# A change to a kernel

A Trainium2 kernel in Tile. Each change is traced through the code before it is run; then its result is given, and at the end why.

## The inputs

From the reference program:

~~~python
D_MODEL = 2048
BATCH = 1
SEQ = 256
DEPTH = 1
D_MLSTM = D_MODEL // 2
N_MLSTM_HEADS = 4
DV_HEAD = D_MLSTM // N_MLSTM_HEADS
DQK_HEAD = DV_HEAD // 2
D_QK = N_MLSTM_HEADS * DQK_HEAD
MLSTM_CHUNK = 128
CONV_WIDTH = 4
D_GMLP = D_MODEL - D_MLSTM
N_GMLP_GROUPS = 8
GMLP_GROUP = D_GMLP // N_GMLP_GROUPS
SPATIAL_CHUNK = 128
D_FF = 5632
N_SUBLAYERS = 3
N_MOD = 3
EPS = 1e-6
D_IN = 2 * D_QK + 2 * D_MLSTM + 2 * N_MLSTM_HEADS + 2 * D_GMLP
SPLITS = tuple(np.cumsum([D_QK, D_QK, D_MLSTM, D_MLSTM, N_MLSTM_HEADS, N_MLSTM_HEADS, D_GMLP])[:].tolist())
kernel_name = "hymba_style_mlstm_gmlp_macaron_adaln"
_first_inputs = setup_inputs
_narrow_inputs = setup_inputs
~~~

The reference program's inputs, by name, type and shape:

~~~text
x: float32 [1, 256, 2048]
c: float32 [1, 2048]
w_ada: float32 [1, 2048, 18432]
b_ada: float32 [1, 18432]
g_pre: float32 [1, 3, 2048]
g_post: float32 [1, 3, 2048]
w_ff_gate: float32 [1, 2, 2048, 5632]
w_ff_up: float32 [1, 2, 2048, 5632]
w_ff_down: float32 [1, 2, 5632, 2048]
w_in: float32 [1, 2048, 5128]
conv_w: float32 [1, 4, 1024]
conv_b: float32 [1, 1024]
b_igate: float32 [1, 4]
b_fgate: float32 [1, 4]
g_mhnorm: float32 [1, 4, 256]
gmlp_ln_g: float32 [1, 1024]
gmlp_ln_b: float32 [1, 1024]
w_spatial: float32 [1, 8, 128, 128]
b_spatial: float32 [1, 8, 128]
w_out: float32 [1, 2048, 2048]
~~~

## The kernel

This version passes the check below.

~~~python
from contextlib import ExitStack
import concourse.bass as bass
import concourse.tile as tile
from concourse import mybir
from concourse.masks import make_identity
from concourse._compat import with_exitstack
F32 = mybir.dt.float32
F32R = mybir.dt.float32r
AF = mybir.ActivationFunctionType
ALU = mybir.AluOpType
AX = mybir.AxisListType
P = 128
D = 2048
S = 256
NT = S // P
NK = D // P
FF = 5632
FB = 512
NBLK = FF // FB
EPS = 1e-6
H = 4
DV = 256
DM = 1024
BIG = 1.0e30
Q0, K0, V0, O0, G0, U0, GV0 = 0, 512, 1024, 2048, 3072, 3080, 4104
@with_exitstack
def tile_layer(
    ctx: ExitStack,
    tc: tile.TileContext,
    x, c, w_ada, b_ada, g_pre, g_post, w_ff_gate, w_ff_up, w_ff_down, w_in,
    conv_w, conv_b, b_igate, b_fgate, g_mhnorm, gmlp_ln_g, gmlp_ln_b,
    w_spatial, b_spatial, w_out, out,
):
    nc = tc.nc
    x, out, c = x[0], out[0], c[0]
    w_ada, b_ada, g_pre, g_post = w_ada[0], b_ada[0], g_pre[0], g_post[0]
    w_ff_gate, w_ff_up, w_ff_down = w_ff_gate[0], w_ff_up[0], w_ff_down[0]
    w_in, w_out, conv_w, conv_b = w_in[0], w_out[0], conv_w[0], conv_b[0]
    b_igate, b_fgate, g_mhnorm = b_igate[0], b_fgate[0], g_mhnorm[0]
    gmlp_ln_g, gmlp_ln_b = gmlp_ln_g[0], gmlp_ln_b[0]
    w_spatial, b_spatial = w_spatial[0], b_spatial[0]
    cpool = ctx.enter_context(tc.tile_pool(name="cpool", bufs=1))
    rawp = ctx.enter_context(tc.tile_pool(name="rawp", bufs=8))
    NW = 4
    wsp = ctx.enter_context(tc.tile_pool(name="wsp", bufs=NW))
    big = ctx.enter_context(tc.tile_pool(name="big", bufs=1))
    tp = ctx.enter_context(tc.tile_pool(name="tp", bufs=6))
    adap = ctx.enter_context(tc.tile_pool(name="adap", bufs=2))
    sm = ctx.enter_context(tc.tile_pool(name="sm", bufs=2))
    psp = ctx.enter_context(tc.tile_pool(name="psp", bufs=8, space=bass.MemoryType.PSUM))
    uid = [0]
    def nm(s):
        uid[0] += 1
        return f"{s}_{uid[0]}"
    def ps():
        return psp.tile([P, 512], F32, tag="ps", name=nm("ps"))
    def t2(shape=(P, 512), dtype=F32):
        return tp.tile(list(shape), dtype, tag="t2", name=nm("t2"))
    def small(shape, tag):
        return sm.tile(list(shape), F32, tag=tag, name=nm(tag))
    free_slots = list(range(9))
    class Half:
        def __init__(self, t):
            self.t = xt[:, t, :]
        def free(self):
            pass
    class Slot:
        def __init__(self, shape, dtype=F32):
            self.i = free_slots.pop(0)
            self.t = big.tile(list(shape), dtype, tag=f"s{self.i}", name=nm("big"))
        def free(self):
            free_slots.append(self.i)
    ident = cpool.tile([P, P], F32, name="ident")
    make_identity(nc, ident)
    ones = cpool.tile([P, P], F32, name="ones")
    nc.gpsimd.memset(ones, 1.0)
    onesr = cpool.tile([P, P], F32R, name="onesr")
    nc.scalar.copy(onesr, ones)
    nhalf = cpool.tile([P, 8], F32, name="nhalf")
    nc.gpsimd.memset(nhalf, -0.5)
    xt = cpool.tile([P, NT, D], F32, name="xt")
    v2r, v1r = t2((64, P)), t2((P, P))
    nc.sync.dma_start(xt[:, 0, :], x[0:P, :])
    nc.sync.dma_start(v2r[0:16], c.rearrange("(k p) -> k p", p=P))
    nc.sync.dma_start(xt[:, 1, :], x[P:2 * P, :])
    nc.sync.dma_start(v2r[16:64], g_pre.rearrange("j (k p) -> (j k) p", p=P))
    nc.sync.dma_start(v1r, b_ada[0:P * P].rearrange("(k p) -> k p", p=P))
    v1 = cpool.tile([P, P], F32, name="v1")
    v2 = cpool.tile([P, 64], F32, name="v2")
    v3 = cpool.tile([P, 48], F32, name="v3")
    cs = cpool.tile([P, NK], F32, name="cs")
    pt = ps()
    nc.tensor.transpose(pt[:, 0:64], v2r, ident[0:64, 0:64])
    nc.scalar.activation(cs, pt[:, 0:16], AF.Silu)
    nc.vector.tensor_copy(v2, pt[:, 0:64])
    pt = ps()
    nc.tensor.transpose(pt[:, 0:P], v1r, ident)
    nc.vector.tensor_copy(v1, pt[:, 0:P])
    hh = cpool.tile([P, NK, S], F32R, name="hh")
    hl = cpool.tile([P, NK, S], F32R, name="hl")
    am = cpool.tile([P, 3, NK], F32, name="am")
    bm = cpool.tile([P, 3, NK], F32, name="bm")
    gg = [None]
    last_split = [None]
    floor = [None, None]
    last_update = [None]
    def behind(ins, other):
        if other is not None:
            tc.add_manual_dep(ins.ins, other.ins.name, mybir.DependencyInfo(
                mybir.DependencyClass.NoSync, mybir.DependencyReason.DATA), reason="order")
    def ada_sums(runs, n):
        acc = adap.tile([P, 2, 512], F32, tag="acc", name=nm("acc"))
        nk = 512 // n
        for k0 in range(0, NK, nk):
            raw = rawp.tile([P, nk, 2, n], F32, tag="raw", name=nm("raw"))
            if runs[1] == runs[0] + n:
                nc.sync.dma_start(
                    raw.rearrange("p k r n -> p k (r n)"),
                    w_ada[k0 * P:(k0 + nk) * P, runs[0]:runs[0] + 2 * n].rearrange("(k p) n -> p k n", p=P))
            else:
                for r in range(2):
                    nc.sync.dma_start(
                        raw[:, :, r, :], w_ada[k0 * P:(k0 + nk) * P, runs[r]:runs[r] + n].rearrange(
                            "(k p) n -> p k n", p=P))
            yield acc
            for j in range(nk):
                k = k0 + j
                a = acc[:, :, 0:n]
                if k == 0:
                    ins = nc.vector.tensor_scalar(a, raw[:, j, :, :], cs[:, 0:1], None, op0=ALU.mult)
                else:
                    ins = nc.vector.scalar_tensor_tensor(
                        a, raw[:, j, :, :], cs[:, k:k + 1], a, op0=ALU.mult, op1=ALU.add)
                if j == 0:
                    behind(ins, last_split[0])
    def ada_cols(a, r, c0, n):
        sub, kind = r // 3, r % 3
        m0, m = c0 // P, n // P
        pa = ps()
        for i in range(m):
            nc.tensor.transpose(pa[:, i * P:(i + 1) * P], a[:, i * P:(i + 1) * P], ident)
        bias = v1[:, r * NK + m0:r * NK + m0 + m]
        dst = (bm if kind == 0 else am)[:, sub, m0:m0 + m]
        nc.vector.tensor_reduce(out=dst, in_=pa[:, 0:n].rearrange("p (m k) -> p m k", k=P), axis=AX.X, op=ALU.add)
        if kind == 0:
            nc.vector.tensor_tensor(out=dst, in0=dst, in1=bias, op=ALU.add)
        else:
            nc.vector.scalar_tensor_tensor(dst, dst, 1.0, bias, op0=ALU.add, op1=ALU.add)
            gp = v2[:, 16 + sub * NK + m0:16 + sub * NK + m0 + m]
            nc.vector.tensor_tensor(out=dst, in0=dst, in1=gp, op=ALU.mult)
    def ada_row(a, sub, c0):
        if gg[0] is None:
            gg[0] = Slot((P, D))
        br = t2((1, 512))
        nc.sync.dma_start(br, b_ada[(3 * sub + 2) * D + c0:(3 * sub + 2) * D + c0 + 512].unsqueeze(0))
        gpb = t2()
        nc.sync.dma_start(gpb, g_post[sub, c0:c0 + 512].partition_broadcast(P))
        nc.vector.tensor_tensor(out=a[0:1, :], in0=a[0:1, :], in1=br, op=ALU.add)
        ah, al = t2(dtype=F32R), t2(dtype=F32R)
        split_act(ah, al, a)
        yield
        pa = ps()
        nc.tensor.matmul(pa, onesr, ah, start=True, stop=False)
        nc.tensor.matmul(pa, onesr, al, start=False, stop=True)
        nc.vector.scalar_tensor_tensor(
            gg[0].t[:, c0:c0 + 512], pa, 0.5 if sub != 1 else 1.0, gpb, op0=ALU.mult, op1=ALU.mult)
        yield
    def ada_unit(r, half):
        c0 = half * 1024
        for acc in ada_sums((r * D + c0, r * D + c0 + 512), 512):
            yield
        for i in range(2):
            if r % 3 == 2:
                pending.append(ada_row(acc[:, i, :], r // 3, c0 + i * 512))
            else:
                later(ada_cols, acc[:, i, :], r, c0 + i * 512, 512)
    class Side:
        def __init__(self, units, n_main):
            self.gens = [ada_unit(r, half) for r, half in units]
            self.rate = 8.0 * len(units) / max(1, n_main)
            self.credit = 0.0
        def step(self):
            self.credit += self.rate
            while self.credit >= 1.0 and self.gens:
                self.credit -= 1.0
                self._one()
        def _one(self):
            while self.gens:
                try:
                    next(self.gens[0])
                    return
                except StopIteration:
                    self.gens.pop(0)
        def drain(self):
            while self.gens:
                self._one()
            flush()
    side = [None]
    pending = []
    def later(fn, *args):
        def one():
            fn(*args)
            yield
        pending.append(one())
    def pump():
        while pending:
            g = pending.pop(0)
            try:
                next(g)
            except StopIteration:
                continue
            pending.insert(0, g)
            return
    def flush():
        while pending:
            pump()
    FULL = [(0, 4, 0), (4, 4, 4), (8, 4, 8), (12, 4, 12)]
    def load_w(src, k0, c0, w):
        raw = rawp.tile([P, 2, 512], F32, tag="raw", name=nm("raw"))
        nc.sync.dma_start(
            raw[:, :, 0:w], src[k0 * P:(k0 + 2) * P, c0:c0 + w].rearrange("(k p) n -> p k n", p=P))
        return raw
    def split_w(rawv, slot, w):
        if slot is None:
            wh = wsp.tile([P, 2, 512], F32R, tag="wh", name=nm("wh"))
            wl = wsp.tile([P, 2, 512], F32R, tag="wl", name=nm("wl"))
        else:
            wh, wl = slot[:, 0], slot[:, 1]
        wh, wl = wh[:, :, 0:w], wl[:, :, 0:w]
        behind(nc.scalar.copy(wh, rawv), floor[1])
        last_split[0] = nc.vector.tensor_tensor(out=wl, in0=rawv, in1=wh.bitcast(F32), op=ALU.subtract)
        behind(last_split[0], floor[0])
        return wh, wl
    def w_tiles(src, segs, c0, slots=(), w=512):
        i = 0
        for k0, nk, at in segs:
            for half in range(nk // 2):
                raw = load_w(src, at + 2 * half, c0, w)
                wh, wl = split_w(raw[:, :, 0:w], slots[i] if i < len(slots) else None, w)
                i += 1
                for j in range(2):
                    yield k0 + half * 2 + j, wh[:, j, :], wl[:, j, :]
                pump()
                if side[0] is not None:
                    side[0].step()
    def mm3(o, lh, ll, rh, rl, start, stop):
        nc.tensor.matmul(o, lh, rh, start=start, stop=False, skip_group_check=True)
        nc.tensor.matmul(o, lh, rl, start=False, stop=False, skip_group_check=True)
        nc.tensor.matmul(o, ll, rh, start=False, stop=stop, skip_group_check=True)
    def hold(src, segs, c0, nw):
        n = sum(nk for _, nk, _ in segs) // 2
        slots = [Slot((P, 2, 2, 512), F32R) for _ in range(n - nw)]
        return list(w_tiles(src, segs, c0, [None] * min(n, nw) + [s_.t for s_ in slots])), slots
    def proj_t(src, c0, segs=FULL, banks=None, first=0):
        banks = banks or [ps(), ps()]
        last = segs[-1][0] + segs[-1][1] - 1
        for k, wh, wl in w_tiles(src, segs, c0):
            for m in range(4):
                o = banks[m // 2][:, (m % 2) * S:(m % 2 + 1) * S]
                mm3(o, wh[:, m * P:(m + 1) * P], wl[:, m * P:(m + 1) * P],
                    hh[:, k, :], hl[:, k, :], k == first and m % 2 == 0, k == last)
        return banks
    def tok_mm(k, wh, wl, t, bank):
        mm3(bank, hh[:, k, t * P:(t + 1) * P], hl[:, k, t * P:(t + 1) * P], wh, wl, k == 0, k == NK - 1)
    def proj_tok(src, c0, begun=None, w=512):
        banks, done = begun or ([ps(), ps()], 0)
        for k, wh, wl in w_tiles(src, FULL[done:], c0, w=w):
            for t in range(NT):
                tok_mm(k, wh, wl, t, banks[t][:, 0:w])
        return banks
    def split_act(dh, dl, src):
        act = nc.scalar.copy(dh, src)
        return nc.vector.tensor_tensor(out=dl, in0=src, in1=dh.bitcast(F32), op=ALU.subtract), act
    def parts():
        p = small((P, 8), "parts")
        nc.gpsimd.memset(p[:, 3:4], EPS)
        return p
    def sumsq(p, q, src):
        junk = t2()
        nc.scalar.activation(junk, src, AF.Square, scale=float(D) ** -0.5, accum_out=p[:, q + q // 3:q + q // 3 + 1])
    def rstd_of(p):
        nc.vector.tensor_reduce(out=p[:, 5:6], in_=p[:, 0:4], axis=AX.X, op=ALU.add)
        nc.vector.tensor_tensor(out=p[:, 6:7], in0=p[:, 4:5], in1=p[:, 5:6], op=ALU.add)
        r = small((P, 1), "rstd")
        nc.gpsimd.tensor_tensor(out=r, in0=p[:, 6:7], in1=nhalf[:, 0:1], op=ALU.pow)
        return r
    def modulate(sub, k0, nk, src, n0, n1, act):
        w = n1 - n0
        hp = t2()[:, 0:nk * w].rearrange("p (k s) -> p k s", s=w)
        for j in range(nk):
            a, b = am[:, sub, k0 + j:k0 + j + 1], bm[:, sub, k0 + j:k0 + j + 1]
            sv = src[:, j * w:(j + 1) * w]
            if act:
                nc.scalar.activation(hp[:, j, :], sv, AF.Identity, bias=b, scale=a)
            else:
                nc.vector.tensor_scalar(hp[:, j, :], sv, a, b, op0=ALU.mult, op1=ALU.add)
        return split_act(hh[:, k0:k0 + nk, n0:n1], hl[:, k0:k0 + nk, n0:n1], hp)
    def x_sumsq(t):
        xp = parts()
        for q in range(4):
            sumsq(xp, q, xt[:, t, q * 512:(q + 1) * 512])
        return rstd_of(xp)
    def normed(t, q, r, after=None):
        n = t2()
        behind(nc.vector.tensor_scalar(n, xt[:, t, q * 512:(q + 1) * 512], r, None, op0=ALU.mult), after)
        return n
    def to_h(sub, t, q, n):
        for i in range(0, 4, 2):
            pn = ps()
            for j in range(2):
                nc.tensor.transpose(pn[:, j * P:(j + 1) * P], n[:, (i + j) * P:(i + j + 1) * P], ident)
            ins = modulate(sub, q * 4 + i, 2, pn, t * P, (t + 1) * P, i == 2)
        return ins
    def pre_norm_q(sub, q, rs, act=False):
        modulate_q(sub, q, transposed_q(q, rs), act)
    def transposed_q(q, rs):
        ns = [normed(t, q, rs[t]) for t in range(NT)]
        pns = [ps(), ps()]
        for k in range(4):
            for t in range(NT):
                transposed_to(pns, k, t, ns[t])
        return pns
    def transposed_to(pns, k, t, n):
        nc.tensor.transpose(pns[k // 2][:, (k % 2) * S + t * P:(k % 2) * S + (t + 1) * P], n[:, k * P:(k + 1) * P], ident)
    def modulate_q(sub, q, pns, act):
        for k2 in range(2):
            modulate(sub, q * 4 + k2 * 2, 2, pns[k2], 0, S, act or k2 == 1)
    def post_norm_t(y, t, r, z, last, xin):
        z3 = z(t)
        xp = None if last else parts()
        for q in range(4):
            c0 = q * 512
            last_update[0] = nc.vector.scalar_tensor_tensor(
                xt[:, t, c0:c0 + 512], z3 if q == 3 else y[t].t[:, c0:c0 + 512], r, xin[t].t[:, c0:c0 + 512],
                op0=ALU.mult, op1=ALU.add)
            if last:
                nc.sync.dma_start(out[t * P:(t + 1) * P, c0:c0 + 512], xt[:, t, c0:c0 + 512])
            else:
                sumsq(xp, q, xt[:, t, c0:c0 + 512])
        return None if last else rstd_of(xp)
    def times_gg(y, t, q, src=None):
        ys = y[t].t[:, q * 512:(q + 1) * 512]
        z = t2() if q == 3 else ys
        nc.vector.tensor_tensor(out=z, in0=ys if src is None else src, in1=gg[0].t[:, q * 512:(q + 1) * 512], op=ALU.mult)
        return z
    def early_w(src, c0, w):
        if src is None:
            return None
        tiles = []
        for half, h in enumerate((hh, hl)):
            raw = load_w(src, 2 * half, c0, w)
            v = h[:, 8:16, :].rearrange("p (a j u) s -> p a j (u s)", a=2, j=2)
            wh, wl = split_w(raw[:, :, 0:w], v, w)
            tiles += [(2 * half + j, wh[:, j, :], wl[:, j, :]) for j in range(2)]
        return tiles
    def boundary(last_mm, evac, times_g, xin, y, yp, free, early, ahead, nxt, src=None, c0=None, w=512):
        kept = [] if nxt is None else early + list(w_tiles(src, [(4, 2 * ahead, 4)], c0, w=w))
        last_mm(0)
        evac(0)
        r = rstd_of(yp[0])
        r0 = post_norm_t(y, 0, r, times_g, nxt is None, xin)
        if nxt is None:
            last_mm(1)
            evac(1)
            r = rstd_of(yp[1])
            post_norm_t(y, 1, r, times_g, True, xin)
            return None
        if ahead == 1:
            floor[0] = last_update[0]
            kept += list(w_tiles(src, [(6, 2, 6)], c0, w=w))
        n0 = [normed(0, q, r0) for q in range(2)]
        last_mm(1)
        for s_ in free:
            s_.free()
        banks = [ps(), ps()]
        evac(1)
        r = rstd_of(yp[1])
        to_h(nxt, 0, 0, n0[0])
        to_h(nxt, 0, 1, n0[1])
        for k, wh, wl in kept:
            tok_mm(k, wh, wl, 0, banks[0][:, 0:w])
        r1 = post_norm_t(y, 1, r, times_g, False, xin)
        pq = [[ps(), ps()] for _ in range(2)]
        for q in range(2):
            n = normed(0, 2 + q, r0, last_update[0])
            for k in range(4):
                transposed_to(pq[q], k, 0, n)
        n1 = [normed(1, q, r1) for q in range(2)]
        to_h(nxt, 1, 0, n1[0])
        floor[:] = to_h(nxt, 1, 1, n1[1])
        for k, wh, wl in kept[:4]:
            tok_mm(k, wh, wl, 1, banks[1][:, 0:w])
        n = normed(1, 2, r1)
        for k in range(4):
            transposed_to(pq[0], k, 1, n)
        modulate_q(nxt, 2, pq[0], False)
        for k, wh, wl in kept[4:]:
            tok_mm(k, wh, wl, 1, banks[1][:, 0:w])
        n = normed(1, 3, r1)
        for k in range(4):
            transposed_to(pq[1], k, 1, n)
        modulate_q(nxt, 3, pq[1], False)
        for s_ in y + xin + gg:
            s_.free()
        gg[0] = None
        return banks, 2
    def swiglu_evac(g, gb, ub):
        for i in range(2):
            sg, gt = t2(), t2()
            nc.scalar.activation(sg, gb[i], AF.Silu)
            nc.vector.tensor_tensor(out=gt, in0=sg, in1=ub[i], op=ALU.mult)
            split_act(g.t[:, 0, 2 * i:2 * i + 2, :], g.t[:, 1, 2 * i:2 * i + 2, :],
                      gt.rearrange("p (k s) -> p k s", s=S))
            yield
    def swiglu_sum(gb, ub, part):
        pv = part.t.rearrange("p k s -> p (k s)")
        gts = []
        for i in range(2):
            sg, gt = t2(), t2()
            nc.vector.tensor_tensor(out=sg, in0=pv[:, i * 512:(i + 1) * 512], in1=gb[i], op=ALU.add)
            nc.scalar.activation(sg, sg, AF.Silu)
            nc.vector.tensor_tensor(out=gt, in0=pv[:, 1024 + i * 512:1024 + (i + 1) * 512], in1=ub[i], op=ALU.add)
            nc.vector.tensor_tensor(out=gt, in0=sg, in1=gt, op=ALU.mult)
            gts.append(gt)
        part.free()
        g = Slot((P, 2, 4, S), F32R)
        for i in range(2):
            split_act(g.t[:, 0, 2 * i:2 * i + 2, :], g.t[:, 1, 2 * i:2 * i + 2, :],
                      gts[i].rearrange("p (k s) -> p k s", s=S))
        return g
    def swiglu_tok(g, gb, ub):
        gts = []
        for t in range(NT):
            sg, gt = t2(), t2()
            nc.scalar.activation(sg, gb[t], AF.Silu)
            nc.vector.tensor_tensor(out=gt, in0=sg, in1=ub[t], op=ALU.mult)
            gts.append(gt)
        yield
        for i in range(2):
            pg = ps()
            for j in range(2):
                for t in range(NT):
                    m = 2 * i + j
                    nc.tensor.transpose(pg[:, j * S + t * P:j * S + (t + 1) * P], gts[t][:, m * P:(m + 1) * P], ident)
            split_act(g.t[:, 0, 2 * i:2 * i + 2, :], g.t[:, 1, 2 * i:2 * i + 2, :],
                      pg.rearrange("p (k s) -> p k s", s=S))
            yield
    def ffn(idx, supers, begun, xin, nxt, nxt_src=None, nxt_c0=None, nxt_w=512):
        y = None
        yp = [parts() for _ in range(NT)]
        def evac_y(si, q, t, bank):
            ys = y[t].t[:, q * 512:(q + 1) * 512]
            if si == 0:
                nc.scalar.copy(ys, bank)
            else:
                nc.vector.tensor_tensor(out=ys, in0=ys, in1=bank, op=ALU.add)
            if si == len(supers) - 1:
                sumsq(yp[t], q, ys)
        for si, blocks in enumerate(supers):
            gs = []
            n = len(blocks)
            for b, segs, part, banks in blocks:
                if si == 0 and begun is not None and not gs:
                    gb = proj_tok(w_ff_gate[idx], b * FB, begun)
                    ub = proj_tok(w_ff_up[idx], b * FB)
                elif part is not None:
                    gb = proj_t(w_ff_gate[idx], b * FB, segs, None, segs[0][0])
                    ub = proj_t(w_ff_up[idx], b * FB, segs, None, segs[0][0])
                    flush()
                    gs.append(swiglu_sum(gb, ub, part))
                    continue
                else:
                    gb = proj_t(w_ff_gate[idx], b * FB, segs, banks and banks[0])
                    ub = proj_t(w_ff_up[idx], b * FB, segs, banks and banks[1])
                flush()
                gs.append(Slot((P, 2, 4, S), F32R))
                ev = swiglu_tok if si == 0 and begun is not None and len(gs) == 1 else swiglu_evac
                pending.append(ev(gs[-1], gb, ub))
            if y is None:
                y = [Slot((P, D)) for _ in range(NT)] if xin[0].__class__ is Half else [Half(t) for t in range(NT)]
            rows = [(4 * i, 4, 4 * b[0]) for i, b in enumerate(blocks)]
            def mms(k, wh, wl, t):
                g = gs[k // 4].t
                mm3(banks[t], g[:, 0, k % 4, t * P:(t + 1) * P], g[:, 1, k % 4, t * P:(t + 1) * P],
                    wh, wl, k == 0, k == 4 * n - 1)
            for q in range(4):
                banks = [ps(), ps()]
                if si == len(supers) - 1 and q == 2:
                    for s_ in xin:
                        s_.t
                if si == len(supers) - 1 and q == 3:
                    flush()
                    if side[0] is not None:
                        side[0].drain()
                    early = early_w(nxt_src, nxt_c0, nxt_w)
                    kept, slots = hold(w_ff_down[idx], rows, q * 512, NW if nxt is None else 3)
                    def last_mm(t):
                        for k, wh, wl in kept:
                            mms(k, wh, wl, t)
                    return boundary(last_mm, lambda t: evac_y(si, q, t, banks[t]), lambda t: times_gg(y, t, q), xin, y, yp, slots + gs,
                                    early, 1, nxt, nxt_src, nxt_c0, nxt_w)
                else:
                    for k, wh, wl in w_tiles(w_ff_down[idx], rows, q * 512):
                        for t in range(NT):
                            mms(k, wh, wl, t)
                    for t in range(NT):
                        later(evac_y, si, q, t, banks[t])
                        if si == len(supers) - 1:
                            later(times_gg, y, t, q)
            if si < len(supers) - 1:
                for g in gs:
                    g.free()
    gate_up = (w_ff_gate[0], w_ff_up[0])
    rs = [x_sumsq(t) for t in range(NT)]
    def ada_pair(c0, n):
        for acc in ada_sums((D + c0, c0), n):
            yield
        for i in range(2):
            ada_cols(acc[:, i, 0:n], 1 - i, c0, n)
    ns = [normed(t, 0, rs[t]) for t in range(NT)]
    pns = [ps() for _ in range(4)]
    for k in range(4):
        for t in range(NT):
            nc.tensor.transpose(pns[k][:, t * P:(t + 1) * P], ns[t][:, k * P:(k + 1) * P], ident)
    for _ in ada_pair(0, 512):
        pass
    for k in range(4):
        ins = modulate(0, k, 1, pns[k], 0, S, k % 2 == 1)
        if k == 0:
            floor[0] = ins[0]
    def spill(part, u, banks):
        for i in range(2):
            nc.scalar.copy(part.t.rearrange("p k s -> p (k s)")[:, u * 1024 + i * 512:u * 1024 + (i + 1) * 512],
                           banks[i])
            yield
    class First:
        def __init__(self):
            self.credit = 0.0
            self.rate = 0.9
            self.q = 1
            self.gen = ada_pair(512, 512)
        def step(self):
            if self.gen is None:
                ffn0_side.step()
                return
            self.credit += self.rate
            while self.credit >= 1.0 and self.gen:
                self.credit -= 1.0
                self.one()
        def one(self):
            try:
                next(self.gen)
            except StopIteration:
                pre_norm_q(0, self.q, rs, True)
                self.q += 1
                self.gen = ada_pair(self.q * 512, 512) if self.q < 4 else None
                self.one() if self.gen else None
        def until(self, q):
            while self.q <= q:
                self.one()
    first = First()
    side[0] = first
    ffn0_side = Side([(r, i) for r in (3, 4, 2, 6) for i in range(2)], 97)
    supers = [[], [], []]
    for bs, n in (((0, 1, 2, 3, 4), 1), ((5, 6), 2), ((7,), 3)):
        first.until(n - 1)
        for b in bs:
            part = Slot((P, 8, S))
            supers[0 if n > 1 else 1 if b < 4 else 2].append((b, FULL[n:], part, None))
            for u in range(2):
                pending.append(spill(part, u, proj_t(gate_up[u], b * FB, FULL[:n])))
        first.rate = 1.0 if n == 1 else 0.67
    first.until(2)
    banks = [proj_t(gate_up[u], 8 * FB, FULL[:3]) for u in range(2)]
    supers[0].insert(0, (8, FULL[3:], None, banks))
    first.until(3)
    flush()
    supers[2] += [(b, FULL, None, None) for b in (9, 10)]
    side[0] = ffn0_side
    class Reload:
        def __init__(self, t):
            self.slot = None
            self.t_ = t
        @property
        def t(self):
            if self.slot is None:
                self.slot = Slot((P, D))
                nc.sync.dma_start(self.slot.t, x[self.t_ * P:(self.t_ + 1) * P, :])
            return self.slot.t
        def free(self):
            self.slot.free()
    xin = [Reload(t) for t in range(NT)]
    blocks = [(4718, 410), (4308, 410), (3896, 412), (3484, 412), (G0, 412)]
    begun = ffn(0, supers, None, xin, 1, w_in, *blocks[0])
    side[0] = None
    mix_side = Side([(5, 0), (5, 1), (7, 0), (7, 1)], 1)
    mix_side.rate = 0.4
    v3r = t2((48, P))
    nc.sync.dma_start(v3r[0:32], conv_w.rearrange("j (k p) -> (j k) p", p=P))
    nc.sync.dma_start(v3r[32:40], conv_b.rearrange("(k p) -> k p", p=P))
    nc.sync.dma_start(v3r[40:48], b_spatial)
    pt = ps()
    nc.tensor.transpose(pt[:, 0:48], v3r, ident[0:48, 0:48])
    nc.vector.tensor_copy(v3, pt[:, 0:48])
    lng = Slot((P, 2, DM))
    nc.sync.dma_start(lng.t[:, 0, :], gmlp_ln_g.partition_broadcast(P))
    nc.sync.dma_start(lng.t[:, 1, :], gmlp_ln_b.partition_broadcast(P))
    wst_s = Slot((P, 8, P))
    wst = wst_s.t
    wspr = Slot((P, 8, P))
    nc.sync.dma_start(wspr.t, w_spatial.rearrange("g t s -> t g s"))
    for i in range(2):
        pw = ps()
        for j in range(4):
            nc.tensor.transpose(pw[:, j * P:(j + 1) * P], wspr.t[:, i * 4 + j, :], ident)
        nc.scalar.copy(wst[:, i * 4:i * 4 + 4, :], pw.rearrange("p (g t) -> p g t", t=P))
    nc.gpsimd.affine_select(out=wst, in_=wst, pattern=[[0, 8], [1, P]], compare_op=ALU.is_ge,
                            fill=0.0, base=0, channel_multiplier=-1)
    wspr.free()
    gbias = cpool.tile([P, 8], F32, name="gbias")
    nc.sync.dma_start(gbias[:, 0:4], b_igate.partition_broadcast(P))
    nc.sync.dma_start(gbias[:, 4:8], b_fgate.partition_broadcast(P))
    gv = Slot((P, NT, DM))
    gu = Slot((P, NT, DM))
    gx = cpool.tile([P, NT, 8], F32, name="gx")
    def part_of(c0, w, lo, n):
        a, b = max(c0, lo), min(c0 + w, lo + n)
        return (a - c0, b - c0, a - lo, b - lo) if a < b else None
    def gated_norm(t):
        st = small((P, 2, 6), "bst")
        for i in range(2):
            nc.vector.bn_stats(out=st[:, i, :], in_=gv.t[:, t, i * 512:(i + 1) * 512])
        mv = small((P, 2), "bmv")
        nc.vector.bn_aggr(out=mv, in_=st)
        ve = small((P, 1), "bve")
        nc.vector.tensor_scalar(ve, mv[:, 1:2], EPS, None, op0=ALU.add)
        r = small((P, 1), "brs")
        nc.gpsimd.tensor_tensor(out=r, in0=ve, in1=nhalf[:, 0:1], op=ALU.pow)
        yield
        for i in range(2):
            gvs = gv.t[:, t, i * 512:(i + 1) * 512]
            nc.vector.tensor_scalar(gvs, gvs, mv[:, 0:1], r, op0=ALU.subtract, op1=ALU.mult)
            nc.vector.tensor_tensor(out=gvs, in0=gvs, in1=lng.t[:, 0, i * 512:(i + 1) * 512], op=ALU.mult)
            nc.vector.tensor_tensor(out=gvs, in0=gvs, in1=lng.t[:, 1, i * 512:(i + 1) * 512], op=ALU.add)
            yield
    for i, (c0, w) in enumerate(blocks):
        banks = proj_tok(w_in, c0, begun if i == 0 else None, w)
        side[0] = mix_side
        for t in range(NT):
            for lo, dst in ((GV0, gv), (U0, gu)):
                pt_ = part_of(c0, w, lo, DM)
                if pt_:
                    nc.scalar.activation(dst.t[:, t, pt_[2]:pt_[3]], banks[t][:, pt_[0]:pt_[1]], AF.Gelu_apprx_tanh)
            pt_ = part_of(c0, w, G0, 8)
            if pt_:
                nc.vector.tensor_tensor(out=gx[:, t, :], in0=banks[t][:, 0:8], in1=gbias, op=ALU.add)
        if i == 2:
            for t in range(NT):
                pending.append(gated_norm(t))
    flush()
    lng.free()
    ea = cpool.tile([P, NT, 4], F32, name="ea")
    lf = cpool.tile([P, NT, 4], F32, name="lf")
    ai = cpool.tile([P, NT, 4], F32, name="ai")
    a0b = cpool.tile([P, 4], F32, name="a0b")
    mprev = cpool.tile([P, 4], F32, name="mprev")
    em = cpool.tile([P, 8], F32, name="em")
    pp_s = Slot((P, 13, P))
    pp = pp_s.t[:, 0:12, :].rearrange("p (h a) l -> p h a l", a=3)
    umask = pp_s.t[:, 12, :]
    nc.gpsimd.affine_select(out=umask, in_=ones, pattern=[[1, P]], compare_op=ALU.is_ge,
                            fill=0.0, base=0, channel_multiplier=-1)
    def gates():
        nc.vector.scalar_tensor_tensor(ea, gx[:, :, 4:8], -1.0, gx[:, :, 4:8], op0=ALU.mult, op1=ALU.max)
        nc.scalar.activation(ea, ea, AF.Exp, scale=-1.0)
        nc.scalar.activation(ea, ea, AF.Ln, bias=1.0)
        nc.vector.tensor_scalar(lf, gx[:, :, 4:8], 0.0, None, op0=ALU.min)
        nc.vector.tensor_tensor(out=lf, in0=lf, in1=ea, op=ALU.subtract)
        yield
        dus = []
        for t in range(NT):
            du = t2()
            nc.vector.tensor_tensor(
                out=du.rearrange("p (h l) -> p h l", l=P), in0=umask.unsqueeze(1).to_broadcast([P, 4, P]),
                in1=lf[:, t, :].unsqueeze(2).to_broadcast([P, 4, P]), op=ALU.mult)
            dus.append(du)
        yield
        pb = ps()
        nc.tensor.matmul(pb[:, 0:8], umask, lf.rearrange("p t h -> p (t h)"), start=True, stop=True)
        nc.vector.tensor_tensor(out=ai, in0=gx[:, :, 0:4], in1=pb[:, 0:8].rearrange("p (t h) -> p t h", h=4),
                                op=ALU.subtract)
        dis = []
        for t in range(NT):
            di = t2()
            nc.vector.tensor_tensor(
                out=di.rearrange("p (h l) -> p h l", l=P), in0=ident.unsqueeze(1).to_broadcast([P, 4, P]),
                in1=ai[:, t, :].unsqueeze(2).to_broadcast([P, 4, P]), op=ALU.mult)
            dis.append(di)
        yield
        for t in range(NT):
            pbr, par = ps(), ps()
            nc.tensor.matmul(pbr, ones, dus[t], start=True, stop=True)
            nc.tensor.matmul(par, ones, dis[t], start=True, stop=True)
            ar, br, mr = t2(), t2(), t2()
            nc.scalar.copy(ar, par)
            nc.scalar.copy(br, pbr)
            yield
            for h in range(H):
                sl = slice(h * P, (h + 1) * P)
                nc.vector.tensor_tensor_scan(mr[:, sl], ar[:, sl], ar[:, sl],
                                             0.0 if t == 0 else mprev[:, h:h + 1], op0=ALU.max, op1=ALU.max)
            br3 = br.rearrange("p (h l) -> p h l", l=P)
            mr3 = mr.rearrange("p (h l) -> p h l", l=P)
            mm_ = t2()
            nc.gpsimd.affine_select(out=mm_.rearrange("p (h l) -> p h l", l=P), in_=mr3,
                                    pattern=[[0, 4], [1, P]], compare_op=ALU.is_ge, fill=BIG,
                                    base=0, channel_multiplier=-1)
            if t == 0:
                nc.vector.tensor_tensor(out=mprev, in0=br3[:, :, P - 1], in1=mr3[:, :, P - 1], op=ALU.add)
                nc.vector.tensor_tensor(out=a0b, in0=ai[:, 0, :], in1=br3[:, :, P - 1], op=ALU.add)
            mt = t2()
            nc.vector.tensor_tensor(out=mt, in0=mr, in1=br, op=ALU.add)
            for h in range(H):
                sl = slice(h * P, (h + 1) * P)
                nc.scalar.activation(pp[:, h, 2 * t, :], mm_[:, sl], AF.Exp, bias=ai[:, t, h:h + 1], scale=-1.0)
                if t == 1:
                    nc.scalar.activation(pp[:, h, 1, :], mr[:, sl], AF.Exp, bias=a0b[:, h:h + 1], scale=-1.0)
            yield
            pe = ps()
            for h in range(H):
                nc.tensor.transpose(pe[:, h * P:(h + 1) * P], mt[:, h * P:(h + 1) * P], ident)
            nc.scalar.activation(em[:, t * 4:t * 4 + 4], pe.rearrange("p (h l) -> p h l", l=P)[:, :, 0], AF.Exp,
                                 scale=-1.0)
            yield
    cat = [None] * 4
    def to_cat(src, base, k2):
        pc = ps()
        for j in range(2):
            k = k2 * 2 + j
            for t in range(NT):
                nc.tensor.transpose(pc[:, j * S + t * P:j * S + (t + 1) * P], src.t[:, t, k * P:(k + 1) * P], ident)
        split_act(cat[base].t[:, k2 * 2:k2 * 2 + 2, :], cat[base + 1].t[:, k2 * 2:k2 * 2 + 2, :],
                  pc.rearrange("p (k s) -> p k s", s=S))
    def spatial():
        for i in range(2):
            for t in range(NT):
                pz = ps()
                for j in range(4):
                    g = i * 4 + j
                    nc.tensor.matmul(pz[:, j * P:(j + 1) * P], wst[:, g, :], gv.t[:, t, g * P:(g + 1) * P],
                                     start=True, stop=True)
                for j in range(4):
                    g = i * 4 + j
                    us = gu.t[:, t, g * P:(g + 1) * P]
                    nc.vector.scalar_tensor_tensor(us, pz[:, j * P:(j + 1) * P], v3[:, 40 + g:41 + g], us,
                                                   op0=ALU.add, op1=ALU.mult)
                yield
        gv.free()
        wst_s.free()
        cat[2], cat[3] = Slot((P, 8, S), F32R), Slot((P, 8, S), F32R)
        for k2 in range(4):
            to_cat(gu, 2, k2)
            yield
        gu.free()
    qk = Slot((P, 8, S))
    def conv(i, banks):
        for m in range(4):
            ch = i * 4 + m
            srcp = banks[m // 2][:, (m % 2) * S:(m % 2 + 1) * S]
            dst = qk.t[:, ch, :]
            nc.vector.tensor_scalar(dst, srcp, v3[:, 24 + ch:25 + ch], v3[:, 32 + ch:33 + ch],
                                    op0=ALU.mult, op1=ALU.add)
            for j in (2, 1, 0):
                sh = 3 - j
                nc.vector.scalar_tensor_tensor(
                    dst[:, sh:S], srcp[:, 0:S - sh], v3[:, j * 8 + ch:j * 8 + ch + 1], dst[:, sh:S],
                    op0=ALU.mult, op1=ALU.add)
            nc.scalar.activation(dst, dst, AF.Silu)
            if m % 2:
                yield
    pending.append(gates())
    pending.append(spatial())
    for i in range(2):
        banks = proj_t(w_in, i * 512)
        pending.insert(0, conv(i, banks))
    vv = Slot((P, NT, H, DV + 1))
    nc.gpsimd.memset(vv.t[:, :, :, DV:DV + 1], 1.0)
    mix_side.rate = 0.65
    def v_half(i):
        banks = proj_tok(w_in, V0 + i * 512)
        for t in range(NT):
            nc.scalar.copy(vv.t[:, t, 2 * i:2 * i + 2, 0:DV], banks[t].rearrange("p (h e) -> p h e", e=DV))
    v_half(0)
    flush()
    sps = []
    def scores():
        for h in range(H):
            pS = ps()
            nc.tensor.matmul(pS[:, 0:S], qk.t[:, 4 + h, 0:P], qk.t[:, h, :], start=True, stop=True)
            nc.tensor.matmul(pS[:, S:S + P], qk.t[:, 4 + h, P:S], qk.t[:, h, P:S], start=True, stop=True)
            sp = t2((P, 384))
            nc.vector.scalar_tensor_tensor(
                sp, pS[:, 0:384], float(P) ** -0.5, pp[:, h, :, :].rearrange("p a l -> p (a l)"),
                op0=ALU.mult, op1=ALU.mult)
            sps.append(sp)
            yield
    pending.append(scores())
    v_half(1)
    flush()
    qk.free()
    pp_s.free()
    mix_side.rate = 0.85
    so = Slot((P, NT, DM))
    gmb = Slot((P, DM))
    nc.sync.dma_start(gmb.t, g_mhnorm.rearrange("h e -> (h e)").partition_broadcast(P))
    num = Slot((P, NT, H, DV + 1))
    nsq = cpool.tile([P, NT, 4], F32, name="nsq")
    rec = cpool.tile([P, 8], F32, name="rec")
    qv = cpool.tile([P, 8], F32, name="qv")
    fac = cpool.tile([P, 8], F32, name="fac")
    def values():
        for h in range(H):
            sp = sps[h]
            pn = [ps()[:, 0:DV + 1] for _ in range(NT)]
            nc.tensor.matmul(pn[0], sp[:, 0:P], vv.t[:, 0, h, :], start=True, stop=True)
            nc.tensor.matmul(pn[1], sp[:, P:2 * P], vv.t[:, 0, h, :], start=True, stop=False)
            nc.tensor.matmul(pn[1], sp[:, 2 * P:3 * P], vv.t[:, 1, h, :], start=False, stop=True)
            for t in range(NT):
                nc.scalar.copy(num.t[:, t, h, :], pn[t])
                junk = t2((P, DV))
                nc.scalar.activation(junk, num.t[:, t, h, 0:DV], AF.Square, accum_out=nsq[:, t, h:h + 1])
            yield
        nc.vector.tensor_copy(rec.rearrange("p (t h) -> p t h", h=H), num.t[:, :, :, DV])
        nc.vector.scalar_tensor_tensor(rec, rec, -1.0, rec, op0=ALU.mult, op1=ALU.max)
        nc.vector.tensor_tensor(out=rec, in0=rec, in1=em, op=ALU.max)
        nc.vector.reciprocal(out=rec, in_=rec)
        nc.vector.tensor_tensor(out=qv, in0=nsq.rearrange("p t h -> p (t h)"), in1=rec, op=ALU.mult)
        nc.vector.tensor_tensor(out=qv, in0=qv, in1=rec, op=ALU.mult)
        nc.vector.tensor_scalar(qv, qv, 1.0 / DV, EPS, op0=ALU.mult, op1=ALU.add)
        nc.gpsimd.tensor_tensor(out=qv, in0=qv, in1=nhalf, op=ALU.pow)
        nc.vector.tensor_tensor(out=fac, in0=qv, in1=rec, op=ALU.mult)
        yield
    pending.append(values())
    for i in range(2):
        banks = proj_tok(w_in, O0 + i * 512)
        for t in range(NT):
            ss = so.t[:, t, i * 512:(i + 1) * 512]
            nc.scalar.activation(ss, banks[t], AF.Sigmoid)
            nc.vector.tensor_tensor(out=ss, in0=ss, in1=gmb.t[:, i * 512:(i + 1) * 512], op=ALU.mult)
    flush()
    vv.free()
    gmb.free()
    cat[0], cat[1] = Slot((P, 8, S), F32R), Slot((P, 8, S), F32R)
    def heads():
        for h in range(H):
            hs = slice(h * DV, (h + 1) * DV)
            for t in range(NT):
                nc.vector.scalar_tensor_tensor(so.t[:, t, hs], num.t[:, t, h, 0:DV], fac[:, t * 4 + h:t * 4 + h + 1],
                                               so.t[:, t, hs], op0=ALU.mult, op1=ALU.mult)
            if h:
                to_cat(so, 0, h - 1)
                yield
        to_cat(so, 0, H - 1)
        yield
    yp = [parts() for _ in range(NT)]
    y = None
    def wo_mm(k, wh, wl, t, bank):
        ch, cl = cat[2 * (k // 8)].t, cat[2 * (k // 8) + 1].t
        mm3(bank, ch[:, k % 8, t * P:(t + 1) * P], cl[:, k % 8, t * P:(t + 1) * P], wh, wl, k == 8, k == 7)
    def wo_half(q, half, banks):
        for k, wh, wl in w_tiles(w_out, FULL[2:] if half == 0 else FULL[:2], q * 512):
            for t in range(NT):
                wo_mm(k, wh, wl, t, banks[t])
    def wo_evac(q, t, bank):
        sumsq(yp[t], q, bank)
    mix_side.rate = 1.0
    pending.append(heads())
    b0 = [ps(), ps()]
    wo_half(0, 0, b0)
    flush()
    num.free()
    so.free()
    y = [Slot((P, D)) for _ in range(NT)]
    for q in range(4):
        banks = b0 if q == 0 else [ps(), ps()]
        if q:
            wo_half(q, 0, banks)
        if q < 3:
            wo_half(q, 1, banks)
            for t in range(NT):
                later(wo_evac, q, t, banks[t])
                later(times_gg, y, t, q, banks[t])
        else:
            flush()
            side[0].drain()
            early = early_w(w_ff_gate[1], 0, 512)
            kept, slots = hold(w_out, FULL[:2], q * 512, 2)
            def last_mm(t):
                for k, wh, wl in kept:
                    wo_mm(k, wh, wl, t, banks[t])
            side[0] = None
            begun = boundary(last_mm, lambda t: wo_evac(q, t, banks[t]),
                             lambda t: times_gg(y, t, q, banks[t]), [Half(t) for t in range(NT)], y, yp, slots + cat,
                             early, 2, 2, w_ff_gate[1], 0)
    side[0] = Side([(8, i) for i in range(2)], 100)
    whole = [(b, FULL, None, None) for b in range(NBLK)]
    ffn(1, [whole[0:4], whole[4:8], whole[8:11]], begun, [Half(t) for t in range(NT)], None)
_INS = ["x", "c", "w_ada", "b_ada", "g_pre", "g_post", "w_ff_gate", "w_ff_up", "w_ff_down", "w_in",
        "conv_w", "conv_b", "b_igate", "b_fgate", "g_mhnorm", "gmlp_ln_g", "gmlp_ln_b",
        "w_spatial", "b_spatial", "w_out"]
_OUTS = [((1, 256, 2048), "float32")]
def kernel(**inputs):
    import numpy as _np
    import concourse.bacc as _bacc
    import concourse.tile as _tile
    from concourse import mybir as _mybir
    from concourse.bass_utils import run_bass_kernel_spmd as _run
    nc = _bacc.Bacc("TRN2", target_bir_lowering=False, num_devices=1)
    arrays, args = {}, []
    for name in _INS:
        a = _np.ascontiguousarray(inputs[name])
        arrays[f"in_{name}_dram"] = a
        args.append(nc.dram_tensor(f"in_{name}_dram", a.shape, _mybir.dt.from_np(a.dtype), kind="ExternalInput").ap())
    for i, (shape, dtype) in enumerate(_OUTS):
        dt = _mybir.dt.from_np(_np.dtype(dtype))
        args.append(nc.dram_tensor(f"out_{i}_dram", shape, dt, kind="ExternalOutput").ap())
    with _tile.TileContext(nc) as tc:
        tile_layer(tc, *args)
    r = _run(nc, [arrays], core_ids=[0])
    return r.results[0]["out_0_dram"]
~~~

## The check

Each version is built for the chip and then run in the instruction-level simulator with its race detector on. The run must end, and the outputs must be finite and agree with the reference within bounds. A version can fail by a data race, a semaphore race, a deadlock, NaN or inf, wrong values, a read of memory that it has not written, or a refusal by the build. The simulator fills memory that was never written with NaN and refuses most reads of bytes that still belong to an earlier tile. Tile gives a tile its slot at its first write; tiles of one tag take their slots in the order in which the code first writes them, while other ready work may be reordered; a deadlock over slots is found when the kernel is built. The race detector takes semaphore waits and drains, with what follows from them, as order. Queue order serves between TensorE's matmuls and transposes, except in the row-tile case below; on another engine it does not order a compute instruction's write after an earlier compute instruction's read, whatever the distance. It also counts as data races, when nothing orders them, two engines on one PSUM bank and 32-partition quadrant, reads included; two matmuls from different row tiles of one tiling mode into one bank and quadrant; and two Pool instructions in which different Q7 cores both read or both write the same 16 partitions, the cores being counted from each operand's start partition. A wait on an engine's compute instruction covers its earlier compute instructions. Most reads of SBUF or PSUM bytes last written under another tensor's name are refused, padding included.

## Change 1, to the kernel above

~~~diff
--- before.py
+++ after.py
@@ -560,7 +560,7 @@
                 self.one()
     first = First()
     side[0] = first
-    ffn0_side = Side([(r, i) for r in (3, 4, 2, 6) for i in range(2)], 97)
+    ffn0_side = Side([(r, i) for r in (3, 4, 2) for i in range(2)] + [(6, 0)], 85)
     supers = [[], [], []]
     for bs, n in (((0, 1, 2, 3, 4), 1), ((5, 6), 2), ((7,), 3)):
         first.until(n - 1)
@@ -593,8 +593,8 @@
     blocks = [(4718, 410), (4308, 410), (3896, 412), (3484, 412), (G0, 412)]
     begun = ffn(0, supers, None, xin, 1, w_in, *blocks[0])
     side[0] = None
-    mix_side = Side([(5, 0), (5, 1), (7, 0), (7, 1)], 1)
-    mix_side.rate = 0.4
+    mix_side = Side([(5, 0), (5, 1), (6, 1), (7, 0), (7, 1)], 1)
+    mix_side.rate = 0.5
     v3r = t2((48, P))
     nc.sync.dma_start(v3r[0:32], conv_w.rearrange("j (k p) -> (j k) p", p=P))
     nc.sync.dma_start(v3r[32:40], conv_b.rearrange("(k p) -> k p", p=P))
@@ -785,7 +785,7 @@
         pending.insert(0, conv(i, banks))
     vv = Slot((P, NT, H, DV + 1))
     nc.gpsimd.memset(vv.t[:, :, :, DV:DV + 1], 1.0)
-    mix_side.rate = 0.65
+    mix_side.rate = 0.8
     def v_half(i):
         banks = proj_tok(w_in, V0 + i * 512)
         for t in range(NT):
@@ -809,7 +809,7 @@
     flush()
     qk.free()
     pp_s.free()
-    mix_side.rate = 0.85
+    mix_side.rate = 1.05
     so = Slot((P, NT, DM))
     gmb = Slot((P, DM))
     nc.sync.dma_start(gmb.t, g_mhnorm.rearrange("h e -> (h e)").partition_broadcast(P))
@@ -873,7 +873,7 @@
                 wo_mm(k, wh, wl, t, banks[t])
     def wo_evac(q, t, bank):
         sumsq(yp[t], q, bank)
-    mix_side.rate = 1.0
+    mix_side.rate = 1.15
     pending.append(heads())
     b0 = [ps(), ps()]
     wo_half(0, 0, b0)
~~~

### Trace

1. Hunks in order.
 - `ffn0_side`: unit (6,1) leaves; rate goes from 64/97 = 0.660 to 56/85 = 0.659.
 - `mix_side`: (6,1) enters third; first rate 0.4 → 0.5.
 - Three later rates: 0.65 → 0.8, 0.85 → 1.05, 1.0 → 1.15.

 All of them move the trace positions of ada work, which uses tags `raw`, `acc`, `t2` and `ps`, the gg `Slot`, and am/bm.

2. First hunk. A unit calls `ada_sums(..., 512)`, so `nk = 512 // n` = 1 and it yields 16 times. Seven units need 112 credits. ffn0 steps before its last quarter: 24+32+48+32+44+18 = 198, giving about 130 credits. Units 3, 4, 2 keep their positions, and `side[0].drain()` closes the remainder. gg for sub 0 is made in time as before.

3. Is bm[:, 2] second half written before its reader? Row 6, half 1 writes `bm[:, 2, 8:16]` through `ada_cols`. The first reader is `modulate` with sub 2 in the mixer boundary. `side[0].drain()`, which ends in `flush()`, stands ahead of that boundary and closes this.

4. Mixer credits. `side[0] = mix_side` is set after the i = 0 projection, so blocks 1 to 4 give 32 steps: 16 credits (12.8 before). The two q/k projections give 16 steps: 24 (19.2 before). The 17th `next` ends (5,0) and takes the first yield of (5,1); the 33rd ends (5,1).

5. Does (5,0) finishing earlier move the gg slot? It now ends at q/k step 2, formerly step 11. Pending is then [gates, spatial, row, row] either way, since conv is inserted at the front. By hand: i = 0 pumps gates 8 times; i = 1 pumps conv twice, gates once, spatial five times; v_half(0) pumps conv twice, spatial three times, then step 6 runs `gu.free()` and the first row. The live slots are then cat2, cat3, pp_s, qk, vv, plus gg: 6 of 9. The position is unchanged and the slots suffice.

6. When does (5,1) finish? v_half(0) adds 8 × 0.8: 30.4. In v_half(1) the totals run 31.2, 32.0, 32.8, 33.6, so the 33rd `next` falls at step 4. Formerly v_half(1) ended at 19.2 + 10.4 = 29.6, and the unit ended inside the O projection at its step 4. At that point `values()` had already been pumped for all four heads, ahead of the rows. This order has changed.

7. Follow pending in v_half(1). It starts as [scores]; steps 1 to 4 run h = 0..3, each doing `sp = t2((P, 384))` and `sps.append(sp)`. At the end of step 4 the side appends two `ada_row` generators (c0 = 1024 and 1536). Step 5 ends scores and runs the first row's first part; step 6 its matmuls; step 7 the second row's first part; step 8 its matmuls. `flush()` after v_half(1) finishes any remainder. Only then comes `pending.append(values())`.

8. Count tag `t2`, bufs = 6. The four sp tiles stay live until values does `nc.tensor.matmul(pn[0], sp[:, 0:P], ...)` and its companions. The row first writes br (5th) and gpb (6th). `ah` can take br's slot once `a[0:1, :]` has been summed. `al` then needs a slot: sp0..sp3, gpb and ah hold all six. gpb is read only by the `scalar_tensor_tensor` after both matmuls, and the second of those reads `al`; ah is read by the first matmul and by the split that writes `al` itself. Only an sp can make room.

9. Could the scheduler run the values matmuls early and free sp0? Those write pn, tag `ps`. Tiles of one tag are first written in code order, and the second row's `pa` precedes pn there. That `pa` is first written by `matmul(pa, onesr, ah)` with the second row's ah, a `t2` tile ordered after the blocked `al`. So al waits for sp0's release, sp0 for its matmul into pn, pn for the second `pa`, that `pa` for the second ah, and that ah for al. The cycle closes; reordering other ready work cannot open it, and eight PSUM banks do not help.

10. Remaining places: rates 1.05 and 1.15 only advance (6,1) and row 7, whose `ada_cols` takes one `ps` tile and no `t2`. The margin in step 6 is 0.6 credit at step 4, with four more steps to 36.8, so rounding does not matter.

11. Forecast: the raised 0.8 rate puts two gate rows, each needing gpb, ah and al together, between scores and values while four of six `t2` buffers are held. The slot wait is cyclic on every schedule and should be found when the kernel is built. No data or value fault comes before it.

Verdict before the run: it deadlocks (chance of passing: 4 in 100).

### Result

The version deadlocked.

~~~text
DeadlockException: Deadlock detected!
Tile parts_1884_11585 (needed by I-11586, InstMemset from kernel.py::276) is waiting for a slot of tag 'parts' of pool 'sm' (bufs=2); all of that tag's slots are held by parts_1725_10824, parts_1726_10826.
Tile t2_1613_10310 (needed by I-10312, InstTensorTensor from kernel.py::273) is waiting for a slot of tag 't2' of pool 'tp' (bufs=6); all of that tag's slots are held by t2_1587_10205, t2_1593_10231, t2_1599_10257, t2_1604_10280, t2_1611_10306, t2_1612_10309.
Tile wh_1671_10538 (needed by I-10540, InstTensorCopy from kernel.py::230) is waiting for a slot of tag 'wh' of pool 'wsp' (bufs=4); all of that tag's slots are held by wh_1638_10407, wh_1646_10439, wh_1654_10471, wh_1662_10503.
Tile raw_1685_10627 (needed by I-10628, InstDMACopy from kernel.py::117) is waiting for a slot of tag 'raw' of pool 'rawp' (bufs=8); all of that tag's slots are held by raw_1669_10534, raw_1670_10536, raw_1673_10564, raw_1674_10566, raw_1677_10585, raw_1678_10587, raw_1681_10606, raw_1682_10608.
If the tiles on a line above must be live at the same time, raise bufs= for their tag or give some of them another tag.
  line 927, in kernel: with _tile.TileContext(nc) as tc:
~~~

## Trying a fix

Steps 6 to 9 found it: t2_1613_10310 is `al`; t2_1587_10205 to t2_1604_10280 are the four `sp`, t2_1611_10306 and t2_1612_10309 gpb and ah. Rows of (5,1) must follow `values()`. Placing (6,1) second achieves that with every rate kept; restoring 0.65 alone would not.

~~~diff
--- before.py
+++ after.py
@@ -594,5 +594,5 @@
     begun = ffn(0, supers, None, xin, 1, w_in, *blocks[0])
     side[0] = None
-    mix_side = Side([(5, 0), (5, 1), (6, 1), (7, 0), (7, 1)], 1)
+    mix_side = Side([(5, 0), (6, 1), (5, 1), (7, 0), (7, 1)], 1)
     mix_side.rate = 0.5
     v3r = t2((48, P))
~~~

The 33rd `next` now ends (6,1), whose `ada_cols` takes `ps` but no `t2`. Credits stand at 36.8 before the O projections, so the 49th falls at their step 12, after `values()` is exhausted at step 6. Four steps and `flush()` then carry both rows before `times_gg` reads gg. The two `acc` slots still alternate, each freed in time. The new risk is `ps` pressure from `ada_cols` beside the V banks, which looks small. Chance of passing: 90 in 100.

The patched version passed the check.

The run bears out the cause: with the rates and `t2` count unchanged, reordering two units cured the fault. It does not test the forecast's step counts, and the patched version was not run on a chip. The patch gives up (6,1)'s third place and builds (5,1)'s gates later. No printed line enforces the order against rate changes. "must follow `values()`" is too strong: rows finished before `scores()` would also miss the four held `sp`.

## Why change 1 failed

The deciding rule comes from the stated check: tiles of one tag take their slots in the order in which the code first writes them, while only other ready work may be reordered. It binds both `t2` and `ps`, so neither tag can step past the block. Before the change, credits stood at 29.6 after `v_half(1)`. Unit (5,1) then ended at step 4 of the O projections, with its rows queued behind the `values()` generator.

On a chip. The build stops while the instructions are being ordered, so no program exists and nothing reaches a chip.

The trace in hindsight. Steps 6 to 9 decided it, and they hold. Step 11 is too narrow in blaming the 0.8 rate. With 0.4 kept before it, the sum would be only 32.0 at the end of `v_half(1)`, while 0.5 with the old 0.65 reaches 33.1 at step 6 there. With (5,1) second, the rise to 0.5 is what brings the rows ahead of `values()`; the 0.8 only moves the end of the unit from step 6 to step 4.

The tile numbers bear out the recount: gaps of 6, 6 and 5 between the `sp` tiles match a side load after steps 1 and 2 and none after step 3.

The message confirms step 8's holder list but does not print the `ps` link of step 9.

To carry over. When a change of rate or unit order moves side work in trace order, work out at which step each unit ends, and count the `t2` tiles its follow-up needs together with those held between one stage (`scores`) and its consumer (`values`). Then check whether the consumer's tiles come later in a shared tag such as `ps`.
